# A change to a kernel

A Trainium2 kernel in raw Bass. Each change is traced through the code before it is run; then its result is given, and at the end why.

## The inputs

From the reference program:

~~~python
D_MODEL = 1024
BATCH = 1
SEQ = 256
DEPTH = 2
GRID_W = 64
CTX_LEN = 256
N_MIXERS = 4
EPS = 1e-6
ROPE_THETA = 10000.0
Q_BLOCK = 128
FNET_GROUPS = 8
FNET_GROUP_DIM = D_MODEL // FNET_GROUPS
DIFF_HEAD_DIM = 64
DIFF_HEADS = D_MODEL // (2 * DIFF_HEAD_DIM)
HGRN_EXPAND = 128
HGRN_HEADS = D_MODEL // HGRN_EXPAND
HGRN_HEAD_V = D_MODEL // HGRN_HEADS
HGRN_FORGET_DIM = HGRN_HEADS * HGRN_EXPAND
HGRN_CHUNK = 64
GQA_HEAD_DIM = 128
GQA_Q_HEADS = D_MODEL // GQA_HEAD_DIM
GQA_KV_HEADS = 2
GQA_GROUP = GQA_Q_HEADS // GQA_KV_HEADS
D_FF = -(-8 * D_MODEL // (3 * 256)) * 256
N_FNET_LAYERS = len(range(0, DEPTH, N_MIXERS))
N_DIFF_LAYERS = len(range(1, DEPTH, N_MIXERS))
N_HGRN_LAYERS = len(range(2, DEPTH, N_MIXERS))
N_GQA_LAYERS = len(range(3, DEPTH, N_MIXERS))
DEPTH_2 = 1
D_MIX = D_MODEL
D_LRU = D_MIX // 2
LRU_HEADS = 8
LRU_HEAD_DIM = D_LRU // LRU_HEADS
CONV_WIDTH = 4
LRU_C = 8.0
D_GLA = D_MIX - D_LRU
GLA_HEADS = 4
GLA_DV = D_GLA // GLA_HEADS
TOP_K = 2
def setup_inputs(seed=0):
    out = dict(first_inputs(seed))
    for name, value in second_inputs(seed + 1).items():
        if name != "x":
            out[name + "_2"] = value
    return out
def setup_inputs(seed=0):
    import zlib
    import numpy as np
    out = dict(_drawn_inputs(seed))
    spreads = {}
    factors = {'diff_q_gain': 3.458,
     'diff_k_gain': 4.78,
     'lru_br_2': 18.485,
     'lru_bi_2': 3.961,
     'gla_ba_2': 8.0,
     'b_coarse_2': 8.0,
     'b_fine_2': 8.0,
     'diff_subln_gain': 2.671}
    for name, (base, spread) in spreads.items():
        noise = np.random.default_rng([zlib.crc32(name.encode()), seed]).standard_normal(out[name].shape)
        drawn = base * np.exp(spread * noise) if base else spread * noise
        out[name] = __import__('jax').numpy.asarray(drawn.astype(out[name].dtype))
    for name, factor in factors.items():
        out[name] = (out[name] * factor).astype(out[name].dtype)
    return out
~~~

## The kernel

This version passes the check below. Parts that the changes do not touch are left out, as marked.

~~~python
import math
from contextlib import ExitStack
import numpy as np
import concourse.bass as bass
from concourse import mybir
F32 = mybir.dt.float32
F32R = mybir.dt.float32r
I32 = mybir.dt.int32
U32 = mybir.dt.uint32
ALU = mybir.AluOpType
ACT = mybir.ActivationFunctionType
AX = mybir.AxisListType.X
P = 128
D = 1024
KC = 8
L = 256
L2 = 512
# ... lines 18 to 21 left out
LAM_INIT = 0.8 - 0.6 * math.exp(-0.3 * 1)
# ... lines 23 to 56 left out
class Eng:
# ... lines 58 to 62 left out
    def wait(self, *toks):
        for t in toks:
# ... lines 65 to 72 left out
            self.q.append(lambda e, t=t: e.wait_ge(t.sem, t.val))
    def op(self, fn, deps, inc=True):
# ... lines 75 to 79 left out
        self.q.append(lambda e: fn(e).then_inc(self.sem, 1))
        return Tok(self.sem, self.n)
    def now(self):
        return Tok(self.sem, self.n) if self.n else None
# ... lines 84 to 86 left out
    def tt(self, out, a, b, op, *deps):
        return self.op(lambda e: e.tensor_tensor(out, a, b, op), deps)
    def ts(self, out, a, s1, op0, *deps):
        return self.op(lambda e: e.tensor_scalar(out, a, s1, None, op0), deps)
    def ts2(self, out, a, s1, op0, s2, op1, *deps):
        return self.op(lambda e: e.tensor_scalar(out, a, s1, s2, op0, op1), deps)
    def stt(self, out, a, s, op0, b, op1, *deps):
        return self.op(lambda e: e.scalar_tensor_tensor(out, a, s, b, op0, op1), deps)
# ... lines 95 to 102 left out
    def act(self, out, a, f, *deps, bias=0.0, scale=1.0, acc=None):
        if acc is not None:
            return self.op(lambda e: e.activation(out, a, f, bias=bias, scale=scale, accum_out=acc), deps)
        return self.op(lambda e: e.activation(out, a, f, bias=bias, scale=scale), deps)
    def mm(self, out, lhsT, rhs, start, stop, *deps, inc=False, skip=False):
        return self.op(lambda e: e.matmul(out, lhsT, rhs, start=start, stop=stop, skip_group_check=skip),
                       deps, inc)
    def tr(self, out, a, ident, *deps, inc=False):
        return self.op(lambda e: e.transpose(out, a, ident), deps, inc)
def program(nc, wblk, cols_d, cons_d, small_d, wa2_d, xin_d, dft_d, out_d):
    ctx = ExitStack()
    with ctx:
# ... lines 115 to 118 left out
        T = Eng(sem("s_pe"))
        V = Eng(sem("s_dve"))
        A = Eng(sem("s_act"))
        G = Eng(sem("s_pool"))
# ... lines 123 to 129 left out
        xT = sb("xT", [P, KC, L2])
        rst = sb("rst", [P, 2, L2])
        tmp = sb("tmp", [P, 4, L2])
# ... lines 133 to 140 left out
        def own(name, shape, dt=F32):
            g = nc.sbuf_tensor(name, shape, dt)
            held_mem.append(g)
            return g.__enter__()
        def give_back(keep=0):
            while len(held_mem) > keep:
                held_mem.pop().__exit__(None, None, None)
        whi = own("whi", [P, 2, BW], F32R)
        wlo = own("wlo", [P, 2, BW], F32R)
        hT = own("hT", [P, KC, L2])
        U = own("U", [P, 4, KC, 256])
        dft = own("dft", [P, 1280])
        yh = own("yh", [P, KC, L2], F32R)
        yl = own("yl", [P, KC, L2], F32R)
        def flatten(v):
            return v.rearrange("p a b c -> p (a b c)") if len(v.shape) == 4 else v.rearrange("p a b -> p (a b)")
        def squares(v):
            return flatten(v)[:, 0:KC * L2].rearrange("p (k n) -> p k n", k=KC)
        bank = [ctx.enter_context(nc.psum_tensor(f"bank{i}", [P, 512], F32)) for i in range(8)]
        free = [None] * 8
# ... lines 161 to 163 left out
        def take_bank():
            while avail[rr[0] % len(avail)] in held:
                rr[0] += 1
            i = avail[rr[0] % len(avail)]
            rr[0] += 1
            return i
# ... lines 170 to 176 left out
        def part(mem, off, *shape):
            n = int(np.prod(shape))
            v = mem[:, off:off + n]
            if len(shape) == 2:
                return v.rearrange("p (a b) -> p a b", a=shape[0])
            if len(shape) == 3:
                return v.rearrange("p (a b c) -> p a b c", a=shape[0], b=shape[1])
            return v
        s_in = {}
        def load(name, dst, src):
            s_in[name] = Tok(sem("s_in_" + name), 16)
            A.q.append(lambda e: e.dma_start(dst, src).then_inc(s_in[name].sem, 16))
# ... lines 189 to 191 left out
        load("dft", dft[:, :], dft_d)
# ... lines 193 to 195 left out
        t_eps = G.memset(eps, EPS)
        ident = con("ident")
        ones = con("ones")
# ... lines 199 to 202 left out
        def fetch(tag, used=BW):
            n = len(tags)
            tags.append(tag)
# ... lines 206 to 216 left out
            dst, src = ring_slots[slot][:, 0:used], wblk[n, :, 0:used]
            S.q.append(lambda e: e.dma_start(dst, src).then_inc(s_ring[slot], 16))
# ... lines 219 to 236 left out
        def split_begin():
            if plan and not going:
                tag, used = plan.pop(0)
                n = fetch(tag, used)
                going.append([tag, used, n, parts_n[0] % 2, 0, []])
                parts_n[0] += 1
        def split_piece():
# ... lines 244 to 247 left out
            r = slice(h * used // 4, (h + 1) * used // 4)
            w, hi, lo = ring_slots[slot][:, r], whi[:, j, r], wlo[:, j, r]
            t = A.act(hi, w, ACT.Copy, tok, parts_free[j])
            toks.append((G if h == 1 else V).tt(lo, w, hi.bitcast(F32), ALU.subtract, t, tok))
            going[0][4] += 1
            if h == 3:
                going.pop()
                released[n] = toks
                ahead.append((tag, j, whi[:, j, 0:used], wlo[:, j, 0:used], toks))
        def parts(tag, pieces=4):
# ... lines 258 to 261 left out
            got_tag, j, wh, wl, t = ahead.pop(0)
# ... lines 263 to 267 left out
        def mm3(out, w, x, start, stop, *deps, inc=False, swap=False, skip=False):
            T.wait(*deps)
            for n, (i, j) in enumerate(((0, 0), (0, 1), (1, 0))):
                a, b = (x[i], w[j]) if swap else (w[i], x[j])
                t = T.mm(out, a, b, start and n == 0, stop and n == 2, inc=inc and n == 2, skip=skip)
# ... lines 273 to 275 left out
        t_z = G.memset(cact[:, :, :, :], 0.0)
# ... lines 277 to 280 left out
        def ada_group(layer, cg):
            cond = cact[:, 1 if layer == 2 else 0, :, :]
            for kh in range(2):
                n, w = weights(("ada", layer, cg, kh))
                w = w.rearrange("p (k c) -> p k c", k=4)
                for g in range(4):
                    t = T.mm(bank[7][32 * g:32 * g + 32, :], cond[:, 4 * kh + g, :], w[:, g, :], kh == 0, kh == 1,
                             t_c0, t_c2, ada_rows_ok, inc=(g == 3))
                release(n, t)
            ada_flush()
            ta = A.act(arow[:, :], bank[7][:, :], ACT.Copy, t, T.now() if layer or cg else None)
            ada_rows_ok[:] = [ta]
            ada_turn.append((layer, cg, ta))
        def ada_flush():
            while ada_turn:
                layer, cg, ta = ada_turn.pop(0)
                b = take_bank()
                for j in range(4):
                    t = T.mm(bank[b][:, 2 * j:2 * j + 2], arow[:, j * P:(j + 1) * P], con("sel"), True, True, ta, free[b],
                             s_in["cons"], inc=(j == 3))
                pv = bank[b][:, 0:8].rearrange("p (c s) -> p s c", s=2)
                for s in range(1 if layer == 2 else 2):
                    o = s * 48 + cg * 4
                    free[b] = V.tt(mod[:, layer, o:o + 4], pv[:, s, :], col(f"ada{layer}", cg * 4, 4), ALU.add, t,
                                   s_in["cols"])
                    mod_tok[(layer, s, cg // 2)] = free[b]
        def modcol(layer, s, part, c):
            o = s * 48 + part * 8 + c
            return mod[:, layer, o:o + 1]
        acount = [0]
        def gain_cols(layer, s, part, gname, goff):
            o = acount[0]
            acount[0] += 8
            m = mod[:, layer, s * 48 + part * 8:s * 48 + part * 8 + 8]
            t = V.stt(amod[:, o:o + 8], m, 1.0, ALU.add, col(gname, goff, 8), ALU.mult, mod_tok[(layer, s, part)])
            return amod[:, o:o + 8], t
        def per_chunk(t_src, c):
            return t_src[c] if isinstance(t_src, dict) else t_src
        def sumsq(src, n, t_src, inv, sq, sq_free):
            guard = [V.now(), T.now()]
            b = take_bank()
            for c in range(KC):
                if c % 2:
                    ts = V.tt(sq[:, c, 0:n], src[:, c, :], src[:, c, :], ALU.mult, per_chunk(t_src, c), sq_free)
                else:
                    ts = A.act(sq[:, c, 0:n], src[:, c, :], ACT.Square, per_chunk(t_src, c), sq_free)
                t = T.mm(bank[b][:, 0:n], ones, sq[:, c, 0:n], c == 0, c == KC - 1, free[b], ts, s_in["cons"],
                         inc=(c == KC - 1))
            return rsqrt_of(bank[b][:, 0:n], rst[:, 0, 0:n], inv, t, b, guard)
        def rsqrt_of(src, dst, inv, t, b, guard=None):
            t1 = A.act(dst, src, ACT.Sqrt, t, t_eps, guard, bias=eps, scale=inv)
            free[b] = t1
# ... lines 333 to 352 stand in the diff
            return V.tt(lo, src, hi.bitcast(F32), ALU.subtract, t)
        def columns(tag, nblk, rhs, n, t_rhs, sink, first=0):
            for b in range(first, first + nblk):
                j, wh, wl, tw = parts((tag, b))
                ws = [w.rearrange("p (k c) -> p k c", k=KC) for w in (wh, wl)]
                i = None
                for m in range(2):
                    if n == L2 or m == 0:
                        i = take_bank()
                    o = 0 if n == L2 else m * n
                    for k in range(KC):
                        t = mm3(bank[i][:, o:o + n], [w[:, k, m * P:(m + 1) * P] for w in ws], [x[:, k, 0:n] for x in rhs],
                                k == 0, k == KC - 1, free[i], tw, per_chunk(t_rhs, k),
                                inc=(k == KC - 1 and (m == 1 or n == L2)))
                    if n == L2:
                        free[i] = sink(2 * b + m, bank[i][:, :], t)
                    elif m == 1:
                        free[i] = sink(b, bank[i][:, 0:2 * n].rearrange("p (m n) -> p m n", m=2), t)
                parts_free[j] = t
        def rows(tag, first, nblk, lhs, ntile, t_lhs, sink):
            for b in range(first, first + nblk):
                j, wh, wl, tw = parts((tag, b))
                ws = [w.rearrange("p (k c) -> p k c", k=KC) for w in (wh, wl)]
                for pr in range(ntile // 2):
                    i = take_bank()
                    for m in range(2):
                        tile = 2 * pr + m
                        for k in range(KC):
                            t = mm3(bank[i][:, m * 256:(m + 1) * 256], [w[:, k, :] for w in ws],
                                    [x[:, k, tile * P:(tile + 1) * P] for x in lhs], k == 0, k == KC - 1, free[i], tw,
                                    per_chunk(t_lhs, k), inc=(m == 1 and k == KC - 1), swap=True)
                    free[i] = sink(b - first, pr, bank[i][:, :].rearrange("p (m n) -> p m n", m=2), t)
                parts_free[j] = t
        def ffn(layer, n, H, t_h, hid, hsp, sil, t_mem, gate_cols, each):
            hid_tok = []
            sil_ok = {}
            for bp in range(FC // 2):
                ib = {}
                for what in range(2):
                    sl, wh, wl, tw = parts(("fin", layer, 2 * bp + what))
                    ws = [w.rearrange("p (k c) -> p k c", k=KC) for w in (wh, wl)]
                    for m in range(2):
                        i = ib[(what, m)] = take_bank()
                        for k in range(KC):
                            t = mm3(bank[i][:, 0:n], [w[:, k, m * P:(m + 1) * P] for w in ws], [x[:, k, 0:n] for x in H],
                                    k == 0, k == KC - 1, free[i], tw, per_chunk(t_h, k), inc=(k == KC - 1))
# ... lines 399 to 401 left out
                        else:
                            free[i] = V.tt(hid[:, 2 * bp + m, 0:n], sil[:, m, 0:n], bank[i][:, 0:n], ALU.mult, sil_ok[m], t, t_mem)
                            hid_tok.append(free[i])
                    parts_free[sl] = t
                each()
            done = {}
            nsp = 2 if n == L2 else 4
            hsp_free = [t_mem] * nsp
            nh = 4
            for half in range(2):
                ib = [take_bank() for _ in range(nh)]
                held.update(ib)
                hsp_tok = []
                def hid_pair(k):
                    hsp_tok.append(pair_of(hsp[:, k % nsp, 0, 0:n], hsp[:, k % nsp, 1, 0:n], hid[:, k, 0:n], hid_tok[k],
                                           hsp_free[k % nsp]))
                for kb in range(6):
# ... lines 419 to 421 left out
                    for kk in range(kn):
# ... lines 423 to 429 left out
                        for q in range(nh):
                            t = mm3(bank[ib[q]][:, 0:n], [w[:, kk, q * P:(q + 1) * P] for w in ws], hp, k == 0, k == FC - 1,
                                    free[ib[q]], tw, th_, inc=(k == FC - 1 or q == nh - 1))
                            if k == FC - 1:
                                c = half * 4 + q
                                tv = []
                                for s in range(n // L):
                                    tv.append(V.stt(xT[:, c, s * L:(s + 1) * L], bank[ib[q]][:, s * L:(s + 1) * L],
                                                    gate_cols(s, c), ALU.mult, xT[:, c, s * L:(s + 1) * L], ALU.add, t))
                                free[ib[q]] = tv
                                done[c] = tv
# ... lines 441 to 444 left out
            return done
        def everything():
            return [x for x in (T.now(), V.now(), A.now(), G.now()) if x]
        def ffn_phase(layer, n, streams, t_src, gate_cols, each):
            t_mem = everything()
            give_back(2)
            H = (own(f"Hh{layer}", [P, KC, n], F32R), own(f"Hl{layer}", [P, KC, n], F32R))
            hid = own(f"hid{layer}", [P, FC, n if n == L2 else L2])
            hsp = own(f"hsp{layer}", [P, 2 if n == L2 else 4, 2, n], F32R)
            sil = own(f"sil{layer}", [P, 2, n])
            th = norm(streams, n, t_src, squares(hid), t_mem, H, t_mem)
            return ffn(layer, n, H, th, hid, hsp, sil, t_mem + [V.now(), A.now(), T.now()], gate_cols, each)
        pending = [(1, b) for b in range(12)] + [(2, b) for b in range(12)]
        def ada_step(k=1):
            for _ in range(k):
                if pending:
                    ada_group(*pending.pop(0))
# ... lines 462 to 466 left out
        lat, cx, both = (0, L), (L, L2), (0, L2)
        th = norm([(lat, a0l, lambda c: modcol(0, 0, 0, c), t0l), (cx, a0c, lambda c: modcol(0, 1, 0, c), t0c)],
                  L2, s_in["x"], squares(U), None, hT, None)
# ... lines 470 to 472 left out
        t_sq = [V.now(), A.now(), T.now()]
        tu = {}
        cdsd = dft[:, 0:256]
        T.wait(s_in["dft"])
        for t4 in range(4):
            for g2 in range(4):
                i = take_bank()
                for m in range(2):
                    g = 2 * g2 + m
                    t = T.mm(bank[i][:, m * 256:(m + 1) * 256], hT[:, g, t4 * P:(t4 + 1) * P], cdsd, True, True,
                             free[i], th[g], inc=(m == 1))
                src = bank[i][:, :].rearrange("p (m n) -> p m n", m=2)
                dst = U[:, t4, 2 * g2:2 * g2 + 2, :]
                e = (t4 * 4 + g2) % 2
                tu[(t4, g2)] = free[i] = (A.act(dst, src, ACT.Copy, t, t_sq) if e else V.cp(dst, src, t, t_sq))
            ada_group(0, 6 + t4)
        cl = dft[:, 256:768].rearrange("p (t n) -> p t n", t=2)
        nsl = dft[:, 768:1280].rearrange("p (t n) -> p t n", t=2)
        ty = {}
        for g in range(KC):
            i = take_bank()
            for s in range(2):
                n4 = 0
                for t2 in range(2):
                    for r, f in ((0, cl), (1, nsl)):
                        t = T.mm(bank[i][:, s * L:(s + 1) * L], U[:, 2 * s + t2, g, r * P:(r + 1) * P], f[:, t2, :],
                                 n4 == 0, n4 == 3, free[i], tu[(2 * s + t2, g // 2)], inc=(s == 1 and n4 == 3))
                        n4 += 1
            free[i] = ty[g] = pair_of(yh[:, g, :], yl[:, g, :], bank[i][:, :], t)
            if g < 2:
                ada_group(0, 10 + g)
        ada_flush()
        tx = {}
        tmp_ok = {}
        def fnet_sink(c, ps, t):
            a = A.act(tmp[:, c % 4, :], ps, ACT.Identity, t, tmp_ok.get(c - 4), bias=col("fb", c))
            tx[c] = []
            for s in range(2):
                tx[c].append(V.stt(xT[:, c, s * L:(s + 1) * L], tmp[:, c % 4, s * L:(s + 1) * L], modcol(0, s, 2, c), ALU.mult,
                                   xT[:, c, s * L:(s + 1) * L], ALU.add, a, mod_tok[(0, s, 2)]))
            tmp_ok[c] = tx[c]
            return a
        columns("fnet", 4, (yh, yl), L2, ty, fnet_sink)
        a0l, t0l = gain_cols(0, 0, 4, "ng", 8)
        a0c, t0c = gain_cols(0, 1, 4, "ng", 8)
        tx = ffn_phase(0, L2, [(lat, a0l, lambda c: modcol(0, 0, 3, c), t0l), (cx, a0c, lambda c: modcol(0, 1, 3, c), t0c)],
                       tx, lambda s, c: modcol(0, s, 5, c), lambda: ada_step(1))
        ada_step(24)
        ada_flush()
        a1l, t1l = gain_cols(1, 0, 1, "ng", 16)
        a1c, t1c = gain_cols(1, 1, 1, "ng", 16)
        t_ffn = everything()
# ... lines 525 to 530 stand in the diff
        lr = sml("lamrow").rearrange("p (a b) -> p a b", a=4)
        tl = V.tt(tiny[:, 0:64], lr[:, 0, :], lr[:, 1, :], ALU.mult, s_in["small"])
        tl2 = V.tt(tiny[:, 64:128], lr[:, 2, :], lr[:, 3, :], ALU.mult, s_in["small"])
        tl = V.red(lcol[:, 0:2], tiny[:, 0:128].rearrange("p (a b) -> p a b", a=2), ALU.add, tl, tl2)
        tl = A.act(lcol[:, 2:4], lcol[:, 0:2], ACT.Exp, tl)
        tl = V.tt(lcol[:, 4:5], lcol[:, 3:4], lcol[:, 2:3], ALU.subtract, tl)
        t_nlam = V.ts(lcol[:, 5:6], lcol[:, 4:5], -LAM_INIT, ALU.add, tl)
        nlam = lcol[:, 5:6]
        t_sg = V.ts(lcol[:, 6:7], col("sg"), 1.0 - LAM_INIT, ALU.mult, s_in["cols"])
        sgc = lcol[:, 6:7]
        qT = part(att, 0, KC, L)
        kT = part(att, 2048, KC, L2)
        vt = part(att, 6144, 4, D)
        WT = part(att, 10240, 2, 4, L)
        sq = part(att, 10240, 4, L2)
        pbuf = part(att, 12288, 2, 2, L2)
        oT = tmp.rearrange("p a (b n) -> p (a b) n", b=2)
        bd64 = con("bd64")
        perm = con("perm")
        cosd = con("cos").rearrange("p (m n) -> p m n", m=2)
        sind = con("sin").rearrange("p (m n) -> p m n", m=2)
        q_ok, k_ok, v_ok = {}, {}, []
        pend = []
        def head_norm(view, gname, t, n):
            j = pend_n[0] % 2
            pend_n[0] += 1
            tq = G.tt(sq[:, j, :].rearrange("p (m n) -> p m n", m=n), view, view, ALU.mult, t, sq_ok[j])
            b = take_bank()
            tm = T.mm(bank[b][:, :], bd64, sq[:, j, :], True, True, free[b], tq, inc=True)
            sq_ok[j] = tm
            r = rst[:, j, :]
            t2 = rsqrt_of(bank[b][:, :], r, 1.0 / 64, tm, b, rst_ok[j])
            t3 = V.stt(view, view, col(gname), ALU.mult, r.rearrange("p (m n) -> p m n", m=n), ALU.mult, t2, t)
            rst_ok[j] = t3
            return t3
        def rope(view, t):
            b = take_bank()
            pv = bank[b][:, :].rearrange("p (m n) -> p m n", m=2)
            tm = T.mm(pv, perm, view, True, True, free[b], t, inc=True)
# ... lines 570 to 572 left out
            t1 = V.tt(sv, pv, sind, ALU.mult, tm, sq_ok[j])
            free[b] = t1
            t2 = G.tt(view, view, cosd, ALU.mult, tm)
            t3 = G.tt(view, view, sv, ALU.add, t1, t2)
# ... lines 577 to 583 left out
        def q_sink(b, ps, t):
            v = qT[:, 2 * b:2 * b + 2, :]
            ta = A.act(v, ps, ACT.Copy, t, t_ffn)
            later.append(("q", b, ta))
            flush(1)
            return ta
        def k_sink(c, ps, t):
            ta = A.act(kT[:, c, :], ps, ACT.Copy, t, t_ffn)
            later.append(("k", c, ta))
            flush(1)
            return ta
        def flush(keep):
            while len(later) > keep:
                what, i, ta = later.pop(0)
                if what == "q":
                    v = qT[:, 2 * i:2 * i + 2, :]
                    t = head_norm(v, "qg", ta, 2)
                    later2.append(("q", i, t))
                else:
                    v = kT[:, i, :].rearrange("p (m n) -> p m n", m=1)
                    t = head_norm(v, "kg", ta, 1)
                    k_ok[i] = t
                    if i % 2:
                        later2.append(("k", i, [t, k_ok[i - 1]]))
                while len(later2) > min(keep, 1):
                    rope_one()
        def rope_one():
            what, i, t = later2.pop(0)
            if what == "q":
                q_ok[2 * i] = q_ok[2 * i + 1] = rope(qT[:, 2 * i:2 * i + 2, :], t)
            else:
                t = rope(kT[:, i - 1:i + 1, 0:L], t)
                k_ok[i] = [k_ok[i], t]
                k_ok[i - 1] = [k_ok[i - 1], t]
        later2 = []
        columns("din", 4, H, L, th, q_sink)
        columns("din", 4, H, L2, th, lambda c, ps, t: k_sink(c - 8, ps, t), first=4)
        def v_sink(b, pr, ps, t):
            ta = A.act(vt[:, 2 * pr:2 * pr + 2, b * 256:(b + 1) * 256], ps, ACT.Copy, t, t_ffn)
            v_ok.append(ta)
            flush(0)
            return ta
# ... lines 626 to 638 stand in the diff
                pr = slice(64 * c, 64 * c + 64)
                tm = T.mm(bank[b][:, :], qT[pr, h, qt * P:(qt + 1) * P], kT[pr, h, :], True, True, free[b],
# ... lines 641 to 661 stand in the diff
            free[b] = t7
            w_tok[(h, qt)] = t7
        def values(h):
            b = take_bank()
            for k in range(4):
                tm = T.mm(bank[b][:, 0:L], vt[:, k, h * P:(h + 1) * P], WT[:, h % 2, k, :], k == 0, k == 3, free[b],
                          w_tok[(h, 0)], w_tok[(h, 1)], v_ok, inc=(k == 3))
            wt_ok[h % 2] = tm
# ... lines 670 to 700 stand in the diff
                for m in range(2):
                    c = 2 * b + m
                    tx[c] = V.stt(xT[:, c, 0:L], ps[:, m, :], modcol(layer, 0, chunk6, c), ALU.mult, xT[:, c, 0:L],
                                  ALU.add, t, mod_tok[(layer, 0, chunk6)])
                return tx[c]
            return f
        columns("dout", 4, H, L, od, add_sink(1, 2))
        a1l, t1l = gain_cols(1, 0, 4, "ng", 24)
        tx = ffn_phase(1, L, [(lat, a1l, lambda c: modcol(1, 0, 3, c), t1l)], tx, lambda s, c: modcol(1, s, 5, c), lambda: None)
        a2, t2a = gain_cols(2, 0, 1, "gmix", 0)
        t_ffn = everything()
        give_back(2)
        H = (own("Hh2", [P, KC, L], F32R), own("Hl2", [P, KC, L], F32R))
        M = (own("Mh", [P, KC, L], F32R), own("Ml", [P, KC, L], F32R))
        wls = own("wls", [P, 2, KC * 16], F32R)
        mx = own("mx", [P, 14608])
        th = norm([(lat, a2, lambda c: modcol(2, 0, 0, c), t2a)], L, tx, part(mx, 0, KC, L2), t_ffn, H, t_ffn)
        t_ffn = t_ffn + everything()
        lx = part(mx, 0, 4, 260)
        ly = part(mx, 1040, 4, L)
        gq = part(mx, 2064, 2, L)
        gk = part(mx, 2576, 2, L)
        gv = part(mx, 3088, 2, 512)
        gg = part(mx, 4112, 4, L)
        xc = part(mx, 5136, 4, L)
        lr_ = part(mx, 6160, 4, L)
        li_ = part(mx, 7184, 4, L)
        la = part(mx, 0, 4, L)
        w0 = part(mx, 8208, 4, L)
        w1 = part(mx, 9232, 4, L)
        glr = part(mx, 10256, L)
        sq = part(mx, 10512, KC, L2)
        mix = tmp.rearrange("p a (b n) -> p (a b) n", b=2)
        tz = G.memset(lx[:, :, 0:3], 0.0, t_ffn)
        got = {}
        def in_sink(b, ps, t):
            if b < 2:
                r = A.act(lx[:, 2 * b:2 * b + 2, 3:3 + L], ps, ACT.Copy, t, t_ffn)
            elif b < 4:
                r = A.act(ly[:, 2 * b - 4:2 * b - 2, :], ps, ACT.Gelu_apprx_tanh, t, t_ffn)
            elif b == 4:
                r = V.ts(gq[:, :, :], ps, 0.125, ALU.mult, t, t_ffn)
            elif b == 5:
# ... lines 744 to 749 left out
        def gv_sink(b, pr, ps, t):
            r = V.cp(gv[:, :, b * 256:(b + 1) * 256], ps, t, t_ffn)
            gv_tok.append(r)
            return r
        twl = pair_of(wls[:, 0, :], wls[:, 1, :], sml("wlr"), s_in["small"], t_ffn)
        wl2 = [wls[:, x, :].rearrange("p (k c) -> p k c", k=KC) for x in range(2)]
        b = take_bank()
        for k in range(KC):
            tm = mm3(bank[b][0:16, 0:L], [w[:, k, :] for w in wl2], [x[:, k, :] for x in H], k == 0, k == KC - 1, free[b],
                     th[k], twl, inc=(k == KC - 1))
        free[b] = tglr = V.cp(glr[0:16, :], bank[b][0:16, 0:L], tm, t_ffn)
        flat = lambda v: v.rearrange("p a b -> p (a b)")
        xs = {}
        def log1p_first(e, s, q, t):
            t = V.ts(s, e, 2.0, ALU.add, t)
            t = V.recip(s, s, t)
            t = V.tt(s, s, e, ALU.mult, t)
            return V.tt(q, s, s, ALU.mult, t)
        def log1p_last(out, s, q, t):
            t = V.ts(out, q, 2.0 / 13, ALU.mult, t)
            for d_ in (11, 9, 7, 5, 3):
                t = V.stt(out, out, 2.0 / d_, ALU.add, q, ALU.mult, t)
            return V.stt(out, out, 2.0, ALU.add, s, ALU.mult, t)
# ... lines 773 to 778 left out
        def gates_z():
            zb = take_bank()
            for m in range(2):
                tm = T.mm(bank[zb][:, m * L:(m + 1) * L], wa2[:, m * P:(m + 1) * P], glr[0:16, :], True, True, free[zb],
                          tglr, s_in["wa2"], inc=(m == 1))
            t = None
            for m in range(2):
                t = V.ts(gz[:, m * L:(m + 1) * L], bank[zb][:, m * L:(m + 1) * L], col("gba", m), ALU.add, tm, t_ffn)
            free[zb] = t
            t = V.ts(gs, gz, -1.0, ALU.mult, t)
            t = V.tt(gs, gs, gz, ALU.min, t)
            xs["e"] = A.act(ge, gs, ACT.Exp, t)
        def gates_first():
            xs["q"] = log1p_first(ge, gs, gw_, xs["e"])
        def gates_log():
            t = log1p_last(gt, gs, gw_, xs["q"])
            t = V.stt(gt, gz, 0.0, ALU.min, gt, ALU.subtract, t)
            xs["log"] = V.ts(gt, gt, 1.0 / 16, ALU.mult, t)
        def gates_sum():
            tb = []
            for m in range(8):
                o = gz[:, m * 64:(m + 1) * 64]
                i_ = gt[:, m * 64:(m + 1) * 64]
                tb.append(V.op(lambda e, o=o, i_=i_: e.tensor_tensor_scan(o, i_, i_, 0.0, ALU.add, ALU.bypass), (xs["log"],)))
            xs["e3"] = []
            for m in range(8):
                xs["e3"].append(A.act(ge[:, m * 64:(m + 1) * 64], gb[:, m * 64:(m + 1) * 64], ACT.Exp, tb,
                                      bias=gb[:, m * 64 + 63:m * 64 + 64], scale=-1.0))
            xs["e1"] = A.act(gs, gb, ACT.Exp, tb)
            xs["e2"] = A.act(gw_, gb, ACT.Exp, tb, scale=-1.0)
            xs["e4"] = A.act(dec, bl[:, :, 63], ACT.Exp, tb)
        def gates_qk():
            xs["ke"] = G.tt(ke, flat(gk), ge, ALU.mult, xs["e3"], got[5])
            xs["qd"] = V.tt(flat(gq), flat(gq), gs, ALU.mult, xs["e1"], got[4])
            xs["kd"] = V.tt(kd, flat(gk), gw_, ALU.mult, xs["e2"], got[5])
        def keys_turn():
            b = take_bank()
            for m in range(2):
                for t2 in range(2):
                    tm = T.tr(bank[b][:, (2 * m + t2) * P:(2 * m + t2 + 1) * P], ke[:, m * L + t2 * P:m * L + (t2 + 1) * P],
                              ident, free[b], xs["ke"], inc=(m == 1 and t2 == 1))
            free[b] = xs["ket"] = A.act(ket, bank[b][:, :], ACT.Copy, tm)
        def st(pr, m, n):
            return xT[pr, 2 * m + n // 2, L + (n % 2) * P:L + (n % 2 + 1) * P]
        st_tok = {}
        def states():
            for n in range(3):
                half = slice(64 * (n % 2), 64 * (n % 2) + 64)
                b = take_bank()
                for m in range(2):
                    o = (2 * m + n // 2) * P
                    tm = T.mm(bank[b][:, m * 256:(m + 1) * 256], ket[half, o:o + P], gv[half, n // 2, m * 256:(m + 1) * 256],
                              True, True, free[b], xs["ket"], gv_tok, inc=(m == 1))
                for m in range(2):
                    for hh in range(2):
                        pr = slice(64 * hh, 64 * hh + 64)
                        src = bank[b][pr, m * 256 + hh * P:m * 256 + (hh + 1) * P]
                        if n == 0:
                            r = V.cp(st(pr, m, 0), src, tm, t_ffn)
                        else:
                            r = V.stt(st(pr, m, n), st(pr, m, n - 1), dec[pr, m * 4 + n:m * 4 + n + 1], ALU.mult, src,
                                      ALU.add, tm, xs["e4"], st_tok[(n - 1, m, hh)])
                        st_tok[(n, m, hh)] = r
                free[b] = r
        sTb = [rst[:, 0, :], rst[:, 1, :]]
        tm0 = G.memset(rst[:, :, :], 0.0, t_ffn, *[th[k] for k in range(KC)])
# ... lines 845 to 847 left out
        def chunk_scores():
            for t2 in range(2):
                for h in range(4):
                    m, hh = h // 2, h % 2
                    pr = slice(64 * hh, 64 * hh + 64)
                    b = take_bank()
                    o = m * L + t2 * P
                    tm = T.mm(bank[b][:, 0:P], kd[pr, o:o + P], flat(gq)[pr, o:o + P], True, True, free[b], xs["kd"], xs["qd"],
                              inc=True)
                    dst, src = sTb[t2][:, h * P:(h + 1) * P], bank[b][:, 0:P]
                    free[b] = sc_tok[(h, t2)] = V.op(
                        lambda e, dst=dst, src=src: e.copy_predicated(dst, causal, src), (tm, tm0, s_in["cons"]))
        gm, g_sq = [], {}
        def heads(m):
            for hh in range(2):
                h = 2 * m + hh
                pr = slice(64 * hh, 64 * hh + 64)
                b = take_bank()
                for t2 in range(2):
                    T.mm(bank[b][:, t2 * P:(t2 + 1) * P], gv[:, t2, h * P:(h + 1) * P], sTb[t2][:, h * P:(h + 1) * P],
                         t2 == 0, False, free[b], sc_tok[(h, t2)], skip=True)
                for n in range(1, 4):
                    tm = T.mm(bank[b][:, n * 64:(n + 1) * 64], st(pr, m, n - 1),
                              flat(gq)[pr, m * L + n * 64:m * L + (n + 1) * 64], False, n == 3, st_tok[(n - 1, m, hh)],
                              skip=True, inc=(n == 3))
                free[b] = r = A.act(mix[:, 4 + h, :], bank[b][:, 0:L], ACT.Copy, tm, t_ffn)
                oh_tok.append(r)
            v2 = mix[:, 4 + 2 * m:6 + 2 * m, :]
            g_sq[m] = G.tt(sq[:, 1 + m, :].rearrange("p (a b) -> p a b", a=2), v2, v2, ALU.mult, oh_tok, xs["qd"], xs["kd"])
        def heads_norm(pr):
            v2 = mix[:, 4 + 2 * pr:6 + 2 * pr, :]
            b = take_bank()
            tm = T.mm(bank[b][:, :], ones, sq[:, 1 + pr, :], True, True, free[b], g_sq[pr], inc=True)
            r2 = sq[:, 3 + pr, :]
            t2_ = rsqrt_of(bank[b][:, :], r2, 1.0 / P, tm, b, xs["ke"])
            t3 = V.stt(v2, v2, col("gn"), ALU.mult, r2.rearrange("p (a b) -> p a b", a=2), ALU.mult, t2_)
            t3 = V.tt(v2, v2, gg[:, 2 * pr:2 * pr + 2, :], ALU.mult, t3, got[8 + pr])
            o2 = slice(4 + 2 * pr, 6 + 2 * pr)
            gm.append(pair_of(M[0][:, o2, :], M[1][:, o2, :], v2, t3, t_ffn))
        tcv = {}
        def conv(i):
            for c in (2 * i, 2 * i + 1):
                t = V.ts2(xc[:, c, :], lx[:, c, 0:L], col("cw", c), ALU.mult, col("cb", c), ALU.add, got[i], tz)
                for k in range(1, 4):
                    t = V.stt(xc[:, c, :], lx[:, c, k:k + L], col("cw", 4 * k + c), ALU.mult, xc[:, c, :], ALU.add, t)
                tcv[c] = t
        sp, se, s_, q_, o_ = (lcol[:, 24 + 4 * i:28 + 4 * i] for i in range(5))
        def decay_rate():
            lamc = col("lam", 0, 4)
            t = V.ts(sp, lamc, -1.0, ALU.mult)
            t2_ = V.tt(se, sp, lamc, ALU.min, t)
            t = A.act(se, se, ACT.Exp, t2_)
            t = log1p_last(o_, s_, q_, log1p_first(se, s_, q_, t))
            t = V.stt(o_, sp, 0.0, ALU.max, o_, ALU.add, t)
            xs["sp"] = V.ts(o_, o_, -8.0, ALU.mult, t)
        def lru_gates():
            for wname, bname, dst in (("wr", "br", lr_), ("wi", "bi", li_)):
                wv = sml(wname).rearrange("p (c n) -> p c n", c=4)
                for c2 in range(2):
                    b = take_bank()
                    for m in range(2):
                        c = 2 * c2 + m
                        tm = T.mm(bank[b][:, m * L:(m + 1) * L], wv[:, c, :], xc[:, c, :], True, True, free[b], tcv[c],
                                  s_in["small"], inc=(m == 1))
                    for m in range(2):
                        c = 2 * c2 + m
                        r = A.act(dst[:, c, :], bank[b][:, m * L:(m + 1) * L], ACT.Sigmoid, tm, t_ffn, bias=col(bname, c))
# ... lines 915 to 917 left out
        def lru_decay():
            for c in range(4):
                t = V.ts(la[:, c, :], lr_[:, c, :], o_[:, c:c + 1], ALU.mult, xs["wr"], xs["sp"], tcv[3], tcv[2], tcv[1], tcv[0])
            xs["th"] = A.act(fw0, fla, ACT.Tanh, t, t_ffn, scale=-1.0)
            xs["a2"] = A.act(fw1, fla, ACT.Exp, t, t_ffn, scale=2.0)
            xs["a"] = A.act(flr, fla, ACT.Exp, t)
            xs["gx"] = G.tt(fli, fli, fxc, ALU.mult, xs["wi"], tcv[3])
        def lru_input():
            t = V.stt(fw1, fw1, 1.0, ALU.add, fw0, ALU.mult, xs["th"], xs["a2"])
            t = V.ts(fw1, fw1, 1e-30, ALU.max, t)
            t = A.act(fw1, fw1, ACT.Sqrt, t)
            xs["u"] = V.tt(fw1, fw1, fli, ALU.mult, t, xs["gx"])
        mx_tok = {}
        def lru_scan():
            for c in range(4):
                a_, u_, o2 = lr_[:, c, :], w1[:, c, :], la[:, c, :]
                r = V.op(lambda e, a_=a_, u_=u_, o2=o2: e.tensor_tensor_scan(o2, a_, u_, 0.0, ALU.mult, ALU.add),
                         (xs["u"], xs["a"]))
                xs[("y", c)] = G.tt(mix[:, c, :], la[:, c, :], ly[:, c, :], ALU.mult, r, got[2], got[3], t_ffn)
        def lru_out():
            for c in range(4):
                mx_tok[c] = pair_of(M[0][:, c, :], M[1][:, c, :], mix[:, c, :], xs[("y", c)], t_ffn)
        def project(b):
            columns("win", 1, H, L, th, in_sink, first=b)
# ... lines 942 to 952 left out
        rows("win", 6, 1, H, 2, th, gv_sink)
# ... lines 954 to 969 left out
        for pr in range(2):
# ... lines 971 to 983 left out
        for t2 in range(2):
# ... lines 985 to 1005 left out
        for t2 in range(2):
            for q in range(2):
                bb = take_bank()
                for k in range(4):
                    t_tr = T.tr(bank[bb][:, k * P:(k + 1) * P], hT[:, 4 * q + k, t2 * P:(t2 + 1) * P], ident, free[bb], th,
                                inc=(k == 3))
                hi, lo = (x[:, t2, q * 512:(q + 1) * 512] for x in h2)
# ... lines 1013 to 1017 left out
        for t2 in range(2):
# ... lines 1019 to 1052 left out
        free[b] = comb_tok[-1]
# ... lines 1054 to 1059 left out
        tm = T.mm(bank[b][:, 64:96], ones, asg[:, 1, :], False, True, inc=True)
# ... lines 1061 to 1063 left out
        pv = bank[b][:, 0:64].rearrange("p (t e) -> p t e", t=2)
        t = V.stt(rk, pv, 1.0, ALU.add, asg, ALU.mult, tm)
        t_rk = V.ts(rkm, rk, -1.0, ALU.add, t)
        free[b] = t_rk
        acc = [0, 1, 2, 3]
        free[7] = ada_rows_ok
# ... lines 1070 to 1094 left out
        T, V, A = Eng(sem("s_pe_r")), Eng(sem("s_dve_r")), Eng(sem("s_act_r"))
# ... lines 1096 to 1109 left out
        def gather(q, c):
# ... lines 1111 to 1118 left out
            dst = xg[:, q % 2, c, :]
# ... lines 1120 to 1134 left out
        def gate_up(p):
# ... lines 1136 to 1144 left out
            t1 = fr[4] = A.act(sgb, bank[4][:, :], ACT.Silu, tg, h_tok.get(p - 1), t_prev)
# ... lines 1146 to 1164 left out
        def down(p):
            lhs = lambda k, i: hidT[:, p % 2, k, 64 * i:64 * i + 64]
            for half in range(2):
                t = side_by_side(bank[6 + half], p, "ed", half, 0, lhs, [fr[6 + half], t_tok[p]], True, True)
                dst = osb[:, p % 2, half * 512:(half + 1) * 512]
# ... lines 1170 to 1199 left out
        T.q.append(lambda e: e.wait_ge(routed[0].sem, routed[0].n).then_inc(s_done, 1))
        T, V, A = Eng(sem("s_pe_d")), Eng(sem("s_dve_d")), Eng(sem("s_act_d"))
# ... lines 1202 to 1209 left out
        for t2 in range(2):
# ... lines 1211 to 1229 left out
        def dense_up(p):
# ... lines 1231 to 1245 left out
            for i in range(2):
                for f in range(4):
                    dst = hide[:, p % 2, i, f, :]
# ... lines 1249 to 1273 left out
        T.q.append(lambda e: e.wait_ge(s_rel, 6 * NE).then_inc(s_done, 1))
# ... lines 1275 to 1278 left out
        T, V, A = (after(x) for x in mains)
        tails = (T, V, A)
        tm = Tok(s_done, 1)
        avail[:] = [4, 5]
        free[4] = free[5] = tm
# ... lines 1284 to 1290 left out
        S.q.append(lambda e: e.dma_start(out_d, hT[:, :, 0:L]).then_inc(s_out, 16))
        S.q.append(lambda e: e.wait_ge(s_out, 16))
# ... lines 1293 to 1318 left out
def constants():
    f = np.zeros((P, NCON), np.float32)
    dft = np.zeros((P, 1280), np.float32)
# ... lines 1322 to 1358 left out
def kernel(**inputs):
# ... lines 1360 to 1430 left out
    cons, dft = constants()
# ... lines 1432 to 1437 left out
~~~

## The check

Each version is built for the chip and then run in the instruction-level simulator with its race detector on. The run must end, and the outputs must be finite and agree with the reference within bounds. A version can fail by a data race, a semaphore race, a deadlock, NaN or inf, wrong values, a read of memory that it has not written, or a refusal by the build. The simulator fills memory that was never written with NaN and refuses most reads of bytes that still belong to an earlier tile.

## Change 1, to the kernel above

~~~diff
--- before.py
+++ after.py
@@ -333,20 +333,29 @@
             return V.recip(dst, dst, t1)
         def norm(streams, n, t_src, sq, sq_free, dst, dst_free):
             tr = sumsq(xT[:, :, 0:n], n, t_src, 1.0 / D, sq, sq_free)
-            done = {}
+            done = {c: [] for c in range(KC)}
+            pair = isinstance(dst, tuple)
+            def finish(c, ys):
+                for ((a, b_), acols, bcol, tk), y, t in ys:
+                    if bcol is not None and pair:
+                        hi, lo = dst[0][:, c, a:b_], dst[1][:, c, a:b_]
+                        t = V.stt(lo, y, bcol(c), ALU.add, hi.bitcast(F32), ALU.subtract, t)
+                    done[c].append(t)
+            prev = None
             for c in range(KC):
-                done[c] = []
-                for (a, b_), acols, bcol, tk in streams:
+                ys = []
+                for stream in streams:
+                    (a, b_), acols, bcol, tk = stream
                     y = dst[:, c, a:b_] if bcol is None else sq[:, c, a:b_]
                     t = V.stt(y, xT[:, c, a:b_], acols[:, c:c + 1], ALU.mult, rst[:, 0, a:b_], ALU.mult, tr, tk,
                               dst_free if bcol is None else None)
-                    if bcol is not None and isinstance(dst, tuple):
-                        hi, lo = dst[0][:, c, a:b_], dst[1][:, c, a:b_]
-                        t = A.act(hi, y, ACT.Identity, t, tk, dst_free, bias=bcol(c))
-                        t = V.stt(lo, y, bcol(c), ALU.add, hi.bitcast(F32), ALU.subtract, t)
-                    elif bcol is not None:
-                        t = A.act(dst[:, c, a:b_], y, ACT.Identity, t, tk, dst_free, bias=bcol(c))
-                    done[c].append(t)
+                    if bcol is not None:
+                        t = A.act((dst[0] if pair else dst)[:, c, a:b_], y, ACT.Identity, t, tk, dst_free, bias=bcol(c))
+                    ys.append((stream, y, t))
+                if prev:
+                    finish(*prev)
+                prev = (c, ys)
+            finish(*prev)
             return done
         def pair_of(hi, lo, src, *deps):
             t = A.act(hi, src, ACT.Copy, *deps)
@@ -525,6 +534,7 @@
         give_back(2)
         H = (own("Hh", [P, KC, L2], F32R), own("Hl", [P, KC, L2], F32R))
         att = own("att", [P, 14336])
+        heads_sq = own("heads_sq", [P, L2])
         th = norm([(lat, a1l, lambda c: modcol(1, 0, 0, c), t1l), (cx, a1c, lambda c: modcol(1, 1, 0, c), t1c)],
                   L2, tx, part(att, 0, KC, L2), t_ffn, H, t_ffn)
         t_ffn = t_ffn + everything()
@@ -626,13 +636,11 @@
         rows("din", 8, 4, H, 4, th, v_sink)
         flush(0)
         w_tok = {}
-        pb_ok = [None, None]
         wt_ok = [None, None]
-        wq_ok = [None, None]
         o_tok = []
         def scores(h, qt):
             res = []
-            j = (2 * h + qt) % 2
+            j = (2 * h + qt) % 3
             sc_ = tiny[:, 16 * j:16 * j + 16]
             for c in range(2):
                 b = take_bank()
@@ -641,21 +649,22 @@
                           q_ok[h], k_ok[h], inc=True)
                 t1 = V.red(sc_[:, c:c + 1], bank[b][:, :], ALU.max, tm, wq_ok[j])
                 t1 = V.ts(sc_[:, 2 + c:3 + c], sc_[:, c:c + 1], -0.125, ALU.mult, t1)
-                t2 = A.act(pbuf[:, j, c, :], bank[b][:, :], ACT.Exp, t1, pb_ok[j], bias=sc_[:, 2 + c:3 + c], scale=0.125,
+                t2 = A.act(pbufs[j][:, c, :], bank[b][:, :], ACT.Exp, t1, pb_ok[j], bias=sc_[:, 2 + c:3 + c], scale=0.125,
                            acc=sc_[:, 4 + c:5 + c])
                 free[b] = t2
                 res.append(t2)
             t3 = V.recip(sc_[:, 6:8], sc_[:, 4:6], res)
             t4 = V.tt(sc_[:, 8:9], sc_[:, 7:8], nlam, ALU.mult, t3, t_nlam)
-            t5 = V.ts(pbuf[:, j, 1, :], pbuf[:, j, 1, :], sc_[:, 8:9], ALU.mult, t4, res)
-            t6 = V.stt(pbuf[:, j, 0, :], pbuf[:, j, 0, :], sc_[:, 6:7], ALU.mult, pbuf[:, j, 1, :], ALU.add, t5)
+            p0, p1 = pbufs[j][:, 0, :], pbufs[j][:, 1, :]
+            t5 = V.ts(p1, p1, sc_[:, 8:9], ALU.mult, t4, res)
+            t6 = V.stt(p0, p0, sc_[:, 6:7], ALU.mult, p1, ALU.add, t5)
             wq_ok[j] = t6
             return t6
         def turn(h, qt, t6):
-            j = (2 * h + qt) % 2
+            j = (2 * h + qt) % 3
             b = take_bank()
             for k in range(4):
-                tm = T.tr(bank[b][:, k * P:(k + 1) * P], pbuf[:, j, 0, k * P:(k + 1) * P], ident, free[b], t6, inc=(k == 3))
+                tm = T.tr(bank[b][:, k * P:(k + 1) * P], pbufs[j][:, 0, k * P:(k + 1) * P], ident, free[b], t6, inc=(k == 3))
             pb_ok[j] = tm
             t7 = A.act(WT[:, h % 2, :, qt * P:(qt + 1) * P], bank[b][:, :].rearrange("p (k n) -> p k n", k=4), ACT.Copy,
                        tm, wt_ok[h % 2], hold)
@@ -670,31 +679,43 @@
             free[b] = A.act(oT[:, h, :], bank[b][:, 0:L], ACT.Copy, tm, t_ffn)
             o_tok.append(free[b])
         hold = everything()
-        pb_ok = [hold, hold]
-        wq_ok = [hold, hold]
+        pb_ok = [hold] * 3
+        wq_ok = [hold] * 3
+        pbufs = [pbuf[:, 0, :, :], pbuf[:, 1, :, :], rst[:, :, :]]
         jobs = [(h, qt) for h in range(KC) for qt in range(2)]
-        prev = None
+        od, o_sq = {}, {}
+        o_free = [hold]
+        r = squ = heads_sq[:, :].rearrange("p (m n) -> p m n", m=2)
+        def square_heads(pr):
+            o2 = oT[:, 2 * pr:2 * pr + 2, :]
+            o_sq[pr] = G.tt(squ, o2, o2, ALU.mult, o_tok[2 * pr:2 * pr + 2], o_free[0])
+        def norm_heads(pr):
+            o2 = slice(2 * pr, 2 * pr + 2)
+            b = take_bank()
+            pv = bank[b][:, :].rearrange("p (m n) -> p m n", m=2)
+            tm = T.mm(pv, ones, squ, True, True, free[b], o_sq[pr], inc=True)
+            t2 = rsqrt_of(pv, r, 1.0 / P, tm, b, o_free[0])
+            t2 = V.stt(oT[:, o2, :], oT[:, o2, :], sgc, ALU.mult, r, ALU.mult, t2, t_sg)
+            o_free[0] = [tm, t2]
+            od[2 * pr] = od[2 * pr + 1] = pair_of(H[0][:, o2, 0:L], H[1][:, o2, 0:L], oT[:, o2, :], t2, hold)
+        late = []
+        def finish(job):
+            turn(*job)
+            if job[1] == 1:
+                values(job[0])
+                if late:
+                    norm_heads(late.pop(0))
+                if job[0] % 2:
+                    square_heads(job[0] // 2)
+                    late.append(job[0] // 2)
+        running = []
         for h, qt in jobs:
-            cur = (h, qt, scores(h, qt))
-            if prev:
-                turn(*prev)
-                if prev[1] == 1:
-                    values(prev[0])
-            prev = cur
-        turn(*prev)
-        values(prev[0])
-        od = {}
-        so = part(att, 0, 4, L2)
-        tq = G.tt(so.rearrange("p a (b n) -> p (a b) n", b=2), oT[:, :, :], oT[:, :, :], ALU.mult, o_tok, everything())
-        t_att = everything()
-        for pr in range(4):
-            b = take_bank()
-            tm = T.mm(bank[b][:, :], ones, so[:, pr, :], True, True, free[b], tq, inc=True)
-            t2 = rsqrt_of(bank[b][:, :], rst[:, pr % 2, :], 1.0 / P, tm, b, [V.now(), G.now()])
-            o2 = slice(2 * pr, 2 * pr + 2)
-            t2 = V.stt(oT[:, o2, :], oT[:, o2, :], sgc, ALU.mult, rst[:, pr % 2, :].rearrange("p (m n) -> p m n", m=2),
-                       ALU.mult, t2, t_sg)
-            od[2 * pr] = od[2 * pr + 1] = pair_of(H[0][:, o2, 0:L], H[1][:, o2, 0:L], oT[:, o2, :], t2, t_att)
+            running.append((h, qt, scores(h, qt)))
+            if len(running) > 2:
+                finish(running.pop(0))
+        for job in running:
+            finish(job)
+        norm_heads(late.pop(0))
         tx = {}
         def add_sink(layer, chunk6):
             def f(b, ps, t):
~~~

### Trace

**Step 1. Inventory, in diff order.**
- `norm`: the `lo` subtraction for chunk c is issued after chunk c+1's multiply and activation. Touches `sq`, `rst`, `dst`.
- New `heads_sq` [P, 512] F32, allocated after `att`.
- `pb_ok`/`wq_ok` placeholders go. `scores`/`turn` use `j % 3`, and `tiny` gains columns 32..47.
- `pbuf[:, j]` becomes `pbufs[j]`; slot 2 is `rst[:, :, :]`.
- Head normalisation moves inside the attention loop: `square_heads`, `norm_heads`, with one buffer for both `squ` and `r`. `t_att` and `so` disappear, and `pair_of` waits on `hold`.
- Turns run two jobs behind scores instead of one.

**Step 2. `norm`, pair form.** At c=0, V writes `y` in `sq`, A writes hi waiting on `t, tk, dst_free`, `ys` is kept and `prev` is None. At c=1 the same pair is issued, then `finish(0, ys)` issues `V.stt(lo, y, bcol(c), ALU.add, hi.bitcast(F32), ALU.subtract, t)`, where `t` is chunk 0's A token. The last trip issues c=7 and finishes 6; the trailing `finish(*prev)` does 7. Could chunk c+1 overwrite `y` of chunk c? No: `sq[:, c, a:b_]` is separate for each chunk and stream. The `lo` write needs `dst_free`, and the A token carries it.

**Step 3. `norm`, other forms.** With `hT` as destination, `pair` is False, `t` is the A token, and `finish` only appends it. With `bcol` None, `y` is `dst`, and the V token is appended. `done[c]` is still a list per chunk. The unpacking `((a, b_), acols, bcol, tk), y, t` matches `(stream, y, t)`. Each `bcol(c)` is evaluated at issue, so no late binding of `c` arises. The first write of `sq[:, c]` follows `tr`, which follows the last sum matmul.

**Step 4. Space for `heads_sq`.** Above `whi`/`wlo` the phase now holds H 2·8·512·4 = 32768, `att` 14336·4 = 57344 and `heads_sq` 2048, which is 92160 bytes per partition. The later mixer phase starts from the same `give_back(2)` and holds H2 16384, M 16384, `wls` 2·128·4 = 1024 and `mx` 14608·4 = 58432: 92224 bytes. The new sum is 64 bytes below a footprint that the passing version already allocates. The next `give_back(2)` pops `heads_sq` with the rest.

**Step 5. Three slots, by hand.** Trips 0 and 1 issue scores into slots 0 and 1. Trip 2 issues slot 2 and then finishes job 0. Trip 3 reuses slot 0, whose `pb_ok[0] = tm` was set by job 0's turn. A middle trip, 8, uses slot 2 and needs job 5, which trip 7 finished. Trip 15 uses slot 0, and job 12 was finished at trip 14. Jobs 14 and 15 are drained afterwards. The transposes waited on `t6`, so `pb_ok[j]` also covers V's reads of `p0` and `p1`. The `tiny` columns are guarded by `wq_ok[j] = t6`. Columns 32..47 lie inside the `tiny[:, 0:128]` already used, whose lambda work on V precedes `hold`.

**Step 6. Is `rst` free as slot 2?** `head_norm` writes and reads `rst[:, j, :]`, and its last use is issued by `flush(0)` before `hold = everything()`. The first exponential into slot 2 waits on `hold`. The old user was the head normalisation, which now passes `r`, a view of `heads_sq`, to `rsqrt_of`. After the loop, the next `sumsq` takes `guard = [V.now(), T.now()]` before A writes `rst`; that covers the last transposes from slot 2 and V's reads. The shapes agree: `rst[:, :, :]` is [P, 2, 512], like each `pbuf` slot.

**Step 7. In-place `squ` and `r`.** `square_heads(0)` is issued when (1,1) finishes, after `values(1)`; `o_tok[0:2]` then holds both tokens. `norm_heads(0)` runs at (2,1). T reads `squ` after `o_sq[0]`; A writes `r` over those bytes after `tm`, the matmul's completion; V takes the reciprocal, then the `stt` waits on it. Could G's square for pair 1 at (3,1) overwrite `r` too early? It waits on `o_free[0] = [tm, t2]`, where `t2` is that `stt`. Pair 3 is squared at (7,1) and normalised after the drain. At (7,1) `late` is empty before the append, because (6,1) popped pair 2. The first G write waits on `hold`, and every read of these bytes follows a write.

**Step 8. `oT` and H.** The `stt` that overwrites `oT` follows the matmul, which follows G's square, so G's read is over. Other heads write other rows. `pair_of` writes `H[..][:, o2, 0:L]` while attention continues: who still reads H? Only the "din" matmuls, whose last one increments, and `hold` includes `T.now()`. Attention reads `qT`, `kT`, `vt` and `WT`, all in `att`. The dropped `t_att` mostly protected `so`, which lay over `qT`; `so` is gone.

**Step 9. Banks and operands.** `norm_heads` takes one bank, waits `free[b]`, and `rsqrt_of` sets `free[b]` after A's read. No bank stays open across a `take_bank`. `T.mm(pv, ones, squ, ...)` has the same [P, 2, 256] form as `rope`'s `T.mm(pv, perm, view, ...)`, and 512 fp32 fill exactly one 2 KiB bank, the limit the Trainium skill gives for one matmul. G touches only SBUF in `squ` and `oT`, in keeping with its lack of PSUM access. All of V's operands here begin at partition 0, so no V instruction has inputs in different quadrants.

**Step 10. Names, deadlock, consumers.** `pbufs`, `pb_ok`, `wq_ok`, `r` and `squ` are bound before `scores` first runs, and no printed line rebinds `r` at that level before the last `norm_heads`. The inner `finish` of `norm` is local. Each wait names a token already issued in program order, so the shown waits form no cycle. `WT[:, h % 2]` still waits `wt_ok`, and turns remain in job order. `columns("dout", ...)` finds `od[0..7]` filled, each the V token that follows its hi write. The body of `wait` is partly left out; the nested lists used here are no deeper than the `k_ok` ones.

**Step 11. Weighing.** No fault was found. The riskiest new access is slot 2 in `rst`: its entry closes with `pb_ok = [hold] * 3` and its exit with the `guard` in `sumsq`. Next is the in-place buffer, closed by `o_free[0] = [tm, t2]`. The arithmetic is unchanged apart from its order of issue. The forecast is that the version passes.

Verdict before the run: it passes the check (chance of passing: 92 in 100).

### Result

The version passed the check.

## Why change 1 passed

A near version read memory that it had not written, or went out of bounds:

~~~text
RuntimeError: Attempt to read data for sbuf tensor att (id: 35) accessed memory that's potentially conflicting with
  - dft (line 144, 
~~~

From that version to this one:

~~~diff
--- before.py
+++ after.py
@@ -535,4 +535,5 @@
         H = (own("Hh", [P, KC, L2], F32R), own("Hl", [P, KC, L2], F32R))
         att = own("att", [P, 14336])
+        heads_sq = own("heads_sq", [P, L2])
         th = norm([(lat, a1l, lambda c: modcol(1, 0, 0, c), t1l), (cx, a1c, lambda c: modcol(1, 1, 0, c), t1c)],
                   L2, tx, part(att, 0, KC, L2), t_ffn, H, t_ffn)
@@ -685,5 +686,5 @@
         od, o_sq = {}, {}
         o_free = [hold]
-        squ, r = (dft[:, 512 * x:512 * x + 512].rearrange("p (m n) -> p m n", m=2) for x in range(2))
+        r = squ = heads_sq[:, :].rearrange("p (m n) -> p m n", m=2)
         def square_heads(pr):
             o2 = oT[:, 2 * pr:2 * pr + 2, :]
~~~

The change needs scratch for head squares and their reciprocal roots while attention still uses `att`, `tmp` and now `rst`. The easiest place to break is where that scratch lives. `dft` was taken with `own` after `whi`, `wlo`, `hT` and `U`; `give_back(2)` pops everything but the first two, so by the attention phase `dft` is released and `H` and `att` are allocated in the space given back, with `att` over the bytes of `dft`. The near version put `squ` and `r` into `dft[:, 512 * x:512 * x + 512]`. Its message says that a read of `att` touched memory potentially conflicting with `dft`: the simulator refuses most reads of bytes that belong to another tensor. The message does not name the instruction; a read of an `att` view after a write through `dft` is likely.

This version allocates `heads_sq = own("heads_sq", [P, L2])` after `att`, live until the next `give_back(2)`, and sets `r = squ = heads_sq[:, :]...`. One buffer then serves both uses, and that is ordered: the root is written after `tm`, the matmul's read, and the next square waits on `o_free[0] = [tm, t2]`. The rule, that a released tensor's name must not be written over bytes that its successor still has to read, comes from the allocation code and the message.

On a chip. No chip run of this version is shown, and a pass in the simulator leaves that open.

The trace in hindsight. The forecast was right. Steps 4 and 7 decide it: `heads_sq` has its own live space, 92160 bytes against 92224 in the later mixer phase, and every reuse of it is ordered by `tm` and `o_free[0]`. Step 6 closes the other moved storage, `rst`. Step 4 treats the allocation as a matter of space and release only; the trace does not remark that older names such as `dft` are dead there. One sentence of step 8 is false: `t_att` did not protect `so`. In the old code the write of `so` waited on the `everything()` passed to `G.tt`, and `t_att` was taken after it as a wait for the write of `H` in `pair_of`. The conclusion of step 8 stands, because `hold` covers the earlier reads of `H`. Step 10 rested partly on the left-out body of `wait`; the pass settles that the nested token lists are accepted, and that the space fits.

To carry over. When a change takes scratch from a named buffer in a later phase, check that the name is still allocated there: follow `own` and `give_back` to that line. If one buffer serves two uses, find the token that orders each overwrite after the last read.
